# A change to a kernel

A Trainium2 kernel in Tile. Each change is traced through the code before it is run; then its result is given, and at the end why.

## The inputs

From the reference program:

~~~python
D_MODEL = 1024
BATCH = 1
SEQ = 4096
DEPTH = 1
D_MIX = D_MODEL
NORM_EPS = 1e-6
GLA_HEADS = 4
GLA_DK = 64
GLA_DV = 128
GLA_KW = GLA_HEADS * GLA_DK
GLA_VW = GLA_HEADS * GLA_DV
GLA_GATE_RANK = 16
GLA_TAU = 16.0
GLA_CHUNK = 64
RWKV_HEAD = 64
RWKV_W = D_MIX - GLA_VW
RWKV_HEADS = RWKV_W // RWKV_HEAD
RWKV_DECAY_RANK = 64
RWKV_A_RANK = 64
RWKV_GN_EPS = 64e-5
GLA_SPLITS = (GLA_KW, GLA_KW, GLA_VW, GLA_GATE_RANK, GLA_VW)
RWKV_SHIFT_SPLITS = (RWKV_W, RWKV_W, RWKV_W, RWKV_DECAY_RANK, RWKV_A_RANK)
GLA_IN = sum(GLA_SPLITS)
RWKV_SHIFT_W = sum(RWKV_SHIFT_SPLITS)
RWKV_IN = RWKV_SHIFT_W + RWKV_W
IN_WIDTH = GLA_IN + RWKV_IN
kernel_name = "hymba_gla_rwkv7_hybrid"
_drawn_inputs = setup_inputs
def setup_inputs(seed: int = 0) -> dict:
    key = jax.random.key(seed)
    ks = jax.random.split(key, 20)
    n = jax.random.normal
    L = DEPTH
    return {
        "x": n(ks[0], (BATCH, SEQ, D_MODEL), jnp.float32),
        "norm_w": 1.0 + 0.05 * n(ks[1], (L, D_MODEL), jnp.float32),
        "w_in": n(ks[2], (L, D_MODEL, IN_WIDTH), jnp.float32) * D_MODEL ** -0.5,
        "gla_gate_up": n(ks[3], (L, GLA_GATE_RANK, GLA_KW), jnp.float32) * GLA_GATE_RANK ** -0.5,
        "gla_gate_bias": 0.1 * n(ks[4], (L, GLA_KW), jnp.float32),
        "gla_norm_w": 1.0 + 0.05 * n(ks[5], (L, GLA_DV), jnp.float32),
        "rwkv_mu": jax.random.uniform(ks[6], (L, RWKV_SHIFT_W), jnp.float32),
        "rwkv_w0": jax.random.uniform(ks[7], (L, RWKV_W), jnp.float32, -6.0, -1.0),
        "rwkv_w_up": 0.1 * n(ks[8], (L, RWKV_DECAY_RANK, RWKV_W), jnp.float32),
        "rwkv_a0": 0.1 * n(ks[9], (L, RWKV_W), jnp.float32),
        "rwkv_a_up": 0.1 * n(ks[10], (L, RWKV_A_RANK, RWKV_W), jnp.float32),
        "rwkv_k_k": 0.85 + 0.05 * n(ks[11], (L, RWKV_W), jnp.float32),
        "rwkv_k_a": 1.0 + 0.05 * n(ks[12], (L, RWKV_W), jnp.float32),
        "rwkv_r_k": 0.1 * n(ks[13], (L, RWKV_HEADS, RWKV_HEAD), jnp.float32),
        "rwkv_ln_w": 1.0 + 0.05 * n(ks[14], (L, RWKV_W), jnp.float32),
        "rwkv_ln_b": 0.02 * n(ks[15], (L, RWKV_W), jnp.float32),
        "w_out": n(ks[16], (L, D_MIX, D_MODEL), jnp.float32) * D_MIX ** -0.5,
        "final_norm_w": 1.0 + 0.05 * n(ks[17], (D_MODEL,), jnp.float32),
    }
def setup_inputs(seed=0):
    import zlib
    import numpy as np
    out = dict(_drawn_inputs(seed))
    spreads = {}
    factors = {'gla_gate_bias': 3.511,
     'gla_norm_w': 2.685,
     'rwkv_w_up': 4.182,
     'rwkv_a0': 4.006,
     'rwkv_k_k': 3.057,
     'rwkv_k_a': 2.926,
     'rwkv_ln_w': 3.357,
     'rwkv_ln_b': 7.878}
    for name, (base, spread) in spreads.items():
        noise = np.random.default_rng([zlib.crc32(name.encode()), seed]).standard_normal(out[name].shape)
        drawn = base * np.exp(spread * noise) if base else spread * noise
        out[name] = __import__('jax').numpy.asarray(drawn.astype(out[name].dtype))
    for name, factor in factors.items():
        out[name] = (out[name] * factor).astype(out[name].dtype)
    return out
~~~

## The kernel

This version passes the check below.

~~~python
import math
from contextlib import ExitStack
import concourse.bass as bass
import concourse.tile as tile
from concourse import bass_isa, mybir
from concourse.masks import make_identity
from concourse._compat import with_exitstack
F32 = mybir.dt.float32
F16 = mybir.dt.float16
I32 = mybir.dt.int32
U8 = mybir.dt.uint8
AF = mybir.ActivationFunctionType
ALU = mybir.AluOpType
AX = mybir.AxisListType
PSUM = bass.MemoryType.PSUM
DRAM = bass.MemoryType.DRAM
P = 128
DM = 1024
KT = 8
TB = 512
C = 64
NW = {"r": 4, "g": 3, "o": 2}
NSA = 1
NXR = 2
NEWTON = {"a": "a", "g": "a", "c": "c"}
NM = {"g": 5, "r": 5}
STEP = 4
LAG = 2.3
XL = 0.0
PB = {"inr": 1, "ing": 1, "ino": 1, "ch": 1, "y": 1, "ab": 2, "g": 1}
NC = TB // C
DECAY = math.exp(-0.5)
W_WA = 0
W_R, W_RK, W_RV, W_RG = 1, 5, 9, 13
W_Q, W_K, W_V, W_GG = 17, 19, 21, 25
NWT = 29
PK_MU = 0
PK_W0 = 13
PK_A0 = 17
PK_KK = 21
PK_KA = 25
PK_RK = 29
PK_LW = 33
PK_LB = 37
PK_GB = 41
PK_GN = 43
PK_NW = 44
PK_FN = 52
NPK = 60
CK_BONES = 0
CK_GONES = 32
CK_C64 = 64
CK_MC = 128
CK_MG = 256
CK_SM = 384
CK_GM = 896
NCK = 1408
@with_exitstack
def hymba_kernel(ctx, tc, xT, wt, wg, wo, wua, gup, pk, ck, out):
    nc = tc.nc
    nc.scalar.preload_act_table_set("exp_and_others")
    NT = out.shape[1]
    NB = NT // TB
    one = ctx.enter_context(tc.tile_pool(name="one", bufs=1))
    wp = ctx.enter_context(tc.tile_pool(name="wp", bufs=1))
    big = ctx.enter_context(tc.tile_pool(name="big", bufs=1))
    un = ctx.enter_context(tc.tile_pool(name="un", bufs=1))
    rt = ctx.enter_context(tc.tile_pool(name="rt", bufs=1))
    dr = ctx.enter_context(tc.tile_pool(name="dr", bufs=1, space=DRAM))
    psp = ctx.enter_context(tc.tile_pool(name="psp", bufs=1, space=PSUM))
    TABLES = ("pkt", "scl", "invs", "hinv", "mu_s", "omu_s", "carry", "wosc", "woinv", "gnh")
    now = [0.0]
    streams = []
    ready, used, busy = {}, {}, {}
    def parts(ap):
        if ap.tensor.name.rsplit("_", 1)[0] in TABLES:
            return []
        if ap.space == DRAM:
            return [(ap.tensor.name, 0)]
        a = ap.start_partition()
        return [(ap.tensor.name, h) for h in range(a // 64, (a + ap.shape[0] - 1) // 64 + 1)]
    def place(eng, t, d):
        q = busy.setdefault(eng, [])
        while q and q[0][1] < now[0] - 100:
            q.pop(0)
        i = 0
        for i, (a, e) in enumerate(q):
            if t + d <= a:
                break
            t = max(t, e)
        else:
            i = len(q)
        q.insert(i, (t, t + d))
        return t
    def account(eng, out, ins, d, lag):
        rdy = lambda k: (lambda r: r[0] - 0.1 if r[1] == eng and eng in "VSG" else r[0])(ready.get(k, (0.0, "")))
        t = max([0.0] + [rdy(k) for a in ins for k in parts(a)]
                + [used.get(k, 0.0) for k in parts(out)]
                + [rdy(k) for k in parts(out) if eng != "T"])
        if eng == "T":
            t = max(t, now[0])
            now[0] = t + d
        else:
            t = place(eng, t, d)
        for a in ins:
            for k in parts(a):
                used[k] = max(used.get(k, 0.0), t + d + 0.1)
        for k in parts(out):
            ready[k] = (t + d + lag, eng)
    RATE = {"V": (0.07, 1 / 960), "S": (0.2, 1 / 1400), "G": (0.07, 1.6 / 960)}
    class Engine:
        def __init__(self, name, eng):
            self.name, self.eng = name, eng
        def __getattr__(self, op):
            f = getattr(self.eng, op)
            def call(*a, **kw):
                aps = [x for x in list(a) + list(kw.values()) if isinstance(x, bass.AP)]
                if aps:
                    o, ins = aps[0], aps[1:]
                    n = max(math.prod(x.shape) // max(x.shape[0], 1) for x in aps)
                    if self.name == "T":
                        r = ins[-1] if op == "matmul" else ins[0]
                        n = math.prod(r.shape) // r.shape[0] if op == "matmul" else r.shape[0]
                        account("T", o, ins, n * (4 if r.dtype == F32 else 1) / 2400, 0.25)
                    elif self.name == "D":
                        b = math.prod(o.shape) * (2 if o.dtype == F16 else 4)
                        account("D", o, ins, max(0.06, b / 3.6e5), LAG)
                    else:
                        fix, per = RATE[self.name]
                        account(self.name, o, ins, fix + n * per, 0.2)
                return f(*a, **kw)
            return call
    def after(*what):
        t = 0.0
        for x in what:
            if isinstance(x, tuple):
                r = ring.get((x[0], F32))
                for i in range(x[1] if r else 0):
                    y = r[1][(r[0] + i) % len(r[1])]
                    t = max([t] + [used.get(k, 0.0) for k in parts(y)])
            else:
                t = max([t] + [ready.get(k, (0.0, ""))[0] for k in parts(x)])
        return t
    def spawn(gen, prio):
        streams.append([prio, 0.0, None, gen])
    def run():
        while streams:
            can = [s for s in streams if s[2] is None or s[2]()]
            go = [s for s in can if s[1] <= now[0]]
            if not go:
                now[0] = min(s[1] for s in can)
                continue
            s = min(go, key=lambda s: s[0])
            try:
                y = next(s[3])
            except StopIteration:
                streams.remove(s)
                continue
            s[1], s[2] = (now[0], y) if callable(y) else (y, None)
    V, S, G, T, D = (Engine(n, e) for n, e in (("V", nc.vector), ("S", nc.scalar), ("G", nc.gpsimd), ("T", nc.tensor), ("D", nc.sync)))
    ring = {}
    def sb(pool, shape, dt, tag, bufs=1):
        key = (tag, dt)
        if key not in ring:
            ring[key] = [0, [pool.tile(shape, dt, tag=f"{tag}_{i}", name=f"{tag}_{i}") for i in range(bufs)]]
        r = ring[key]
        t = r[1][r[0] % len(r[1])]
        r[0] += 1
        return t
    def tmp():
        return sb(rt, [P, TB], F32, "xr", NXR)
    f4 = lambda t: t.rearrange("p (c t) -> p c t", c=4)
    f3 = lambda t: t.rearrange("p (c t) -> p c t", c=NC)
    xp = [[sb(big, [P, 2, 2, TB], F16, f"x16_{i}_{k}") for k in range(KT // 2)] for i in range(2)]
    x16 = [[x[k // 2][:, k % 2] for k in range(KT)] for x in xp]
    mfree = {k: [sb(big, [P, TB], F32, f"mg{k}{i}") for i in range(n)] for k, n in NM.items()}
    xfirst = (mfree["g"] + mfree["r"])[:KT]
    wot = lambda: sb(wp, [P, 2, KT, P], F16, "wo", NW["o"])
    for k in range(KT):
        D.dma_start(xfirst[k], xT[P * k:P * k + P, 0:TB])
    pkt = sb(one, [P, NPK], F32, "pkt")
    D.dma_start(pkt, pk)
    bones = sb(one, [P, 32], F32, "bones")
    gones = sb(one, [P, 32], F32, "gones")
    c64 = sb(one, [P, 64], F32, "c64")
    smask = sb(one, [P, TB], U8, "smask")
    gmask = sb(one, [P, TB], U8, "gmask")
    D.dma_start(bones, ck[:, CK_BONES:CK_BONES + 32])
    D.dma_start(gones, ck[:, CK_GONES:CK_GONES + 32])
    D.dma_start(c64, ck[:, CK_C64:CK_C64 + 64])
    for m_, o_ in ((smask, CK_SM), (gmask, CK_GM)):
        mt = tmp()
        D.dma_start(mt, ck[:, o_:o_ + TB])
        V.tensor_copy(m_, mt)
    mtmp = tmp().rearrange("p (a i) -> p a i", a=4)[:, 0:2]
    D.dma_start(mtmp, ck[:, CK_MC:CK_MC + 256].rearrange("p (m i) -> p m i", m=2))
    mc = sb(one, [P, 4, P], U8, "mc")
    mg = sb(one, [P, 4, P], U8, "mg")
    for i in range(4):
        V.tensor_copy(mc[:, i, :], mtmp[:, 0, :])
        V.tensor_copy(mg[:, i, :], mtmp[:, 1, :])
    ident = sb(one, [P, P], F32, "ident")
    make_identity(nc, ident)
    wuat = sb(one, [P, 512], F32, "wuat")
    D.dma_start(wuat, wua)
    gupt = sb(one, [P, 256], F32, "gupt")
    G.memset(gupt, 0.0)
    for g in range(4):
        D.dma_start(gupt[32 * g:32 * g + 16, :], gup)
    half_p = sb(one, [P, 12], F32, "half_p")
    V.tensor_scalar_mul(half_p, pkt[:, PK_W0:PK_W0 + 12], 0.5)
    hka = sb(one, [P, 8], F32, "hka")
    V.tensor_scalar_mul(hka[:, 0:4], pkt[:, PK_KA:PK_KA + 4], 0.5)
    V.tensor_scalar(hka[:, 4:8], pkt[:, PK_KA:PK_KA + 4], -0.5, 1.0, ALU.mult, ALU.add)
    omu = sb(one, [P, 13], F32, "omu")
    V.tensor_scalar(omu, pkt[:, PK_MU:PK_MU + 13], -1.0, 1.0, ALU.mult, ALU.add)
    mu_s = sb(one, [P, 13], F32, "mu_s")
    omu_s = sb(one, [P, 13], F32, "omu_s")
    invs = sb(one, [P, 32], F32, "invs")
    hinv = sb(one, [P, 32], F32, "hinv")
    carry = sb(one, [P, 13], F32, "carry")
    V.memset(carry, 0.0)
    gnh = sb(one, [P, 4], F32, "gnh")
    Sst = [sb(one, [P, 64], F32, f"Sst{p}") for p in range(4)]
    Gst = [sb(one, [P, P], F32, f"Gst{j}") for j in range(2)]
    for t in Sst + Gst:
        G.memset(t, 0.0)
    NBUF = 2
    De = [sb(un, [P, NC, P], F32, f"De{i}") for i in range(NBUF)]
    Do = [sb(un, [P, NC, P], F32, f"Do{i}") for i in range(NBUF)]
    Nb = [sb(un, [P, NC, P], F32, f"Nb{i}") for i in range(NBUF)]
    TT = [sb(un, [P, NC, 64], F32, f"TT{i}") for i in range(NBUF)]
    SC = [sb(un, [P, 4, P], F32, f"SC{i}") for i in range(1)]
    for i in range(NBUF):
        G.memset(De[i], 0.0)
        V.memset(Do[i], 0.0)
        G.memset(Nb[i], 0.0)
        V.memset(TT[i], 0.0)
    G.memset(SC[0], 0.0)
    def pow2(mx, s_out, i_out):
        b = sb(rt, [P, 4], F32, "pw", 4)
        V.tensor_scalar_max(b[:, 0:1], mx, 1e-30)
        V.tensor_scalar(b[:, 1:2].bitcast(I32), b[:, 0:1].bitcast(I32), 0x7F800000, None, ALU.bitwise_and)
        V.tensor_scalar(s_out.bitcast(I32), b[:, 1:2].bitcast(I32), -1.0, float(268 << 23), ALU.mult, ALU.add)
        V.tensor_scalar(i_out.bitcast(I32), b[:, 1:2].bitcast(I32), float(-(14 << 23)), None, ALU.add)
    def absmax_scale(src, s_out, i_out):
        m = sb(rt, [P, 2], F32, "am", 4)
        V.tensor_reduce(m[:, 0:1], src, op=ALU.max, axis=AX.XY if len(src.shape) == 3 else AX.X, apply_absolute_value=True)
        G.partition_all_reduce(m[:, 1:2], m[:, 0:1], P, bass_isa.ReduceOp.absmax)
        pow2(m[:, 1:2], s_out, i_out)
    raws = [xp[1][i].rearrange("p k a t -> p (k a t)").bitcast(F32).rearrange("p (k t) -> p k t", k=KT) for i in range(4)]
    hls = [wot(), wot()]
    wdr = [dr.tile([2, P, KT, P], F16, tag=f"wdr{i}", name=f"wdr{i}") for i in range(NWT + KT)]
    wgs = sb(one, [P, 2, KT, 32], F16, "wgs")
    scl = sb(one, [P, 40], F32, "scl")
    wosc = sb(one, [P, KT], F32, "wosc")
    woinv = sb(one, [P, KT], F32, "woinv")
    nwx = sb(one, [P, 10], F32, "nwx")
    split_done = set()
    def split(src, sc, h, l):
        S.activation(h, src, AF.Copy, scale=sc)
        V.scalar_tensor_tensor(l, src, sc, h, ALU.mult, ALU.subtract)
    def get_w(i, st="g"):
        if i not in split_done:
            yield lambda: i in split_done
        if st == "o":
            if done["W"] < NWT + KT:
                yield lambda: done["W"] == NWT + KT
            w = wot()
            w = [w[:, 0], w[:, 1]]
        else:
            w = [sb(wp, [P, KT, P], F16, "w" + st, NW[st]) for _ in range(2)]
        for a in range(2):
            D.dma_start(w[a], wdr[i][a])
        return w
    def load_raw(n, i):
        D.dma_start(raws[n % 4], wt[i] if i < NWT else wo[i - NWT])
    def split_w(n, i):
        raw, hl = raws[n % 4], hls[n % 2]
        if i >= NWT:
            k = i - NWT
            absmax_scale(raw, wosc[:, k:k + 1], woinv[:, k:k + 1])
            split(raw, wosc[:, k:k + 1], hl[:, 0], hl[:, 1])
        else:
            iv = invs[:, i:i + 1]
            absmax_scale(raw, scl[:, i:i + 1], iv)
            split(raw, scl[:, i:i + 1], hl[:, 0], hl[:, 1])
            V.tensor_scalar(iv, iv, nwx[:, 9:10], 0.125 if W_Q <= i < W_K else 1.0, ALU.mult, ALU.mult)
            if W_R <= i < W_RG or i == W_WA:
                j = i - 1 if i else 12
                V.tensor_tensor(mu_s[:, j:j + 1], pkt[:, j:j + 1], iv, ALU.mult)
                V.tensor_tensor(omu_s[:, j:j + 1], omu[:, j:j + 1], iv, ALU.mult)
            elif i >= W_GG or W_RG <= i < W_Q:
                V.tensor_scalar_mul(hinv[:, i:i + 1], iv, 0.5)
                if i >= W_GG:
                    h = i - W_GG
                    V.tensor_tensor(gnh[:, h:h + 1], hinv[:, i:i + 1], pkt[:, PK_GN:PK_GN + 1], ALU.mult)
        D.dma_start(wdr[i].rearrange("a p k t -> p a (k t)"), hl.rearrange("p a k t -> p a (k t)"))
        split_done.add(i)
        done["W"] += 1
    def w_order():
        a = [W_WA] + [w + p for p in range(4) for w in (W_RK, W_R, W_RV, W_RG)]
        g = [x for j in range(2) for x in (W_K + j, W_Q + j, W_V + 2 * j, W_V + 2 * j + 1, W_GG + 2 * j, W_GG + 2 * j + 1)]
        o = []
        while a or g:
            o += a[:3] + g[:2]
            a, g = a[3:], g[2:]
        return o + [NWT + n for n in range(KT)]
    def newton(src, mul, add, mx, st):
        v = sb(rt, [P, P], F32, "nv" + NEWTON[st])
        y = sb(rt, [P, P], F32, "ny" + st)
        t = sb(rt, [P, P], F32, "nt" + NEWTON[st])
        if mx is not None:
            V.tensor_scalar_max(v, src, mx)
        else:
            V.tensor_scalar(v, src, mul, add, ALU.mult, ALU.add)
        V.tensor_scalar(t.bitcast(I32), v.bitcast(I32), 1, None, ALU.logical_shift_right)
        V.tensor_scalar(y.bitcast(I32), t.bitcast(I32), -1.0, float(0x5F1FFFF9), ALU.mult, ALU.add)
        for a, c in ((-0.703952253, 1.681913948), (-0.5, 1.5000003)):
            V.tensor_tensor(t, y, y, ALU.mult)
            V.scalar_tensor_tensor(t, t, a, v, ALU.mult, ALU.mult)
            V.scalar_tensor_tensor(y, t, c, y, ALU.add, ALU.mult)
        return y
    def stat_mm(ps, ones, src):
        for g in range(4):
            T.matmul(ps[32 * g:32 * g + 32, 0:P], lhsT=ones, rhs=src[:, P * g:P * g + P], start=True, stop=True)
    def bcast(rows, heads, o, st):
        d = sb(dr, [heads, 4, P], F32, "bcd" + st, 2)
        if heads == 2:
            D.dma_start(d.rearrange("h g t -> g h t"), rows[0:P:16])
        else:
            D.dma_start(d[0], rows[0:P:32])
        n = P // heads
        D.dma_start(o, d.rearrange("h g t -> h (g t)").unsqueeze(1).broadcast_to((heads, n, TB)))
    def pbank(tag):
        return sb(psp, [P, TB], F32, tag, PB[tag])
    def x_block(b):
        acc = sb(rt, [P, TB], F32, "xacc")
        for k in range(KT):
            xr = sb(rt, [P, TB], F32, "xr", NXR)
            if b > 0:
                D.dma_start(xr, xT[P * k:P * k + P, TB * b:TB * b + TB])
            x = xr if b > 0 else xfirst[k]
            if k == 0:
                S.activation(acc, x, AF.Square)
            else:
                S.activation(xr, x, AF.Square)
                (G if b > 0 else V).tensor_tensor(acc, acc, xr, ALU.add)
        yield after(acc, ("ino", 1))
        ps = pbank("ino")
        stat_mm(ps, gones, acc)
        y = newton(ps[:, 0:P], 1.0 / DM, 1e-6, None, "g")
        rb = sb(rt, [P, TB], F32, "xacc")
        bcast(y, 1, rb, "x")
        xs = x16[b % 2]
        for k in range(KT):
            if b > 0:
                t = sb(rt, [P, TB], F32, "xr", NXR)
                D.dma_start(t, xT[P * k:P * k + P, TB * b:TB * b + TB])
            else:
                t = xfirst[k]
            V.scalar_tensor_tensor(t, t, nwx[:, k:k + 1], rb, ALU.mult, ALU.mult)
            S.copy(xs[k][:, 0, :], t)
            V.tensor_tensor(xs[k][:, 1, :], t, xs[k][:, 0, :], ALU.subtract)
        yield now[0]
    def proj(w, xs, st="g"):
        yield after(w[0], xs[STEP - 1], ("in" + st, 1))
        ps = pbank("in" + st)
        for n, (a, c) in enumerate(((0, 0), (0, 1), (1, 0))):
            for k in range(KT):
                if k % STEP == 0 and n + k > 0:
                    yield after(w[a], xs[k + STEP - 1])
                T.matmul(ps, lhsT=w[a][:, k, :], rhs=xs[k][:, c, :], start=(n == 0 and k == 0), stop=(n == 2 and k == KT - 1))
        return ps
    def shift(ps, j, o):
        a = sb(rt, [P, TB + 1], F32, "sa", NSA)
        S.copy(a[:, 0:1], carry[:, j:j + 1])
        S.activation(a[:, 1:TB + 1], ps, AF.Copy, scale=mu_s[:, j:j + 1])
        V.scalar_tensor_tensor(o, ps, omu_s[:, j:j + 1], a[:, 0:TB], ALU.mult, ALU.add)
        S.copy(carry[:, j:j + 1], a[:, TB:TB + 1])
        return o
    lo, hi = slice(0, 64), slice(64, 128)
    def rwkv_ab(u, p, b, xs, WA):
        de, do, nb, tt = De[u % NBUF], Do[u % NBUF], Nb[u % NBUF], TT[u % NBUF]
        cs_ = slice(P * p, P * p + P)
        tA = lambda tag, n=1: sb(rt, [P, TB], F32, tag, n)
        rk = shift((yield from proj((yield from get_w(W_RK + p, "r")), xs, "r")), 4 + p, tA("rk"))
        rn = tA("rn")
        S.activation(rn, rk, AF.Square, scale=pkt[:, PK_KK + p:PK_KK + p + 1])
        yield after(("ab", 1))
        pz = pbank("ab")
        T.matmul(pz, lhsT=wuat[0:64, cs_], rhs=WA[0:64, :], start=True, stop=True)
        E = tA("E")
        S.activation(E, pz, AF.Tanh, scale=0.5, bias=half_p[:, p:p + 1])
        G.tensor_scalar(E, E, 0.5, 0.5, ALU.mult, ALU.add)
        V.tensor_tensor_scan(E, smask, E, 0.0, ALU.mult, ALU.add)
        EP = sb(rt, [P, NC, C + 1], F32, "EP", 1)
        G.memset(EP[:, :, 0:1], 1.0)
        S.activation(EP[:, :, 1:C + 1], f3(E), AF.Exp, scale=-DECAY)
        S.activation(E, E, AF.Exp, scale=DECAY)
        EM = f3(E)
        PC = sb(rt, [P, NC, 1], F32, "PC", 3)
        V.tensor_copy(PC, EP[:, :, C:C + 1])
        yield after(("ab", 1))
        pa = pbank("ab")
        T.matmul(pa, lhsT=wuat[64:128, cs_], rhs=WA[64:128, :], start=True, stop=True)
        ta = tA("ta")
        S.activation(ta, pa, AF.Tanh, scale=0.5, bias=half_p[:, 4 + p:5 + p])
        kf = tA("kf")
        G.tensor_scalar(kf, ta, hka[:, p:p + 1], hka[:, 4 + p:5 + p], ALU.mult, ALU.add)
        V.tensor_tensor(kf, kf, rk, ALU.mult)
        yield after(rn, ("ab", 1))
        pst = pbank("ab")
        stat_mm(pst, bones, rn)
        bcast(newton(pst[:, 0:P], None, None, 1e-24, "a"), 2, rn, "a")
        V.scalar_tensor_tensor(rn, rk, pkt[:, PK_KK + p:PK_KK + p + 1], rn, ALU.mult, ALU.mult)
        V.scalar_tensor_tensor(ta, ta, 1.0, rn, ALU.add, ALU.mult)
        r = shift((yield from proj((yield from get_w(W_R + p, "r")), xs, "r")), p, tA("r"))
        bk = sb(un, [P, NC, P], F32, "bk", 2)
        yield lambda: done["C"] >= u - 1
        for q_, d_ in ((lo, de), (hi, do)):
            V.tensor_tensor(d_[q_, :, 64:128], f3(r)[q_], EP[q_, :, 1:C + 1], ALU.mult)
        for q_, ob, ok in ((lo, lo, hi), (hi, hi, lo)):
            V.tensor_tensor(bk[q_, :, ok], f3(kf)[q_], EM[q_], ALU.mult)
        V.scalar_tensor_tensor(r, r, pkt[:, PK_RK + p:PK_RK + p + 1], kf, ALU.mult, ALU.mult)
        for q_, d_ in ((lo, de), (hi, do)):
            V.tensor_tensor(d_[q_, :, 0:64], f3(rn)[q_], EP[q_, :, 0:C], ALU.mult)
        for q_, ob, ok in ((lo, lo, hi), (hi, hi, lo)):
            V.scalar_tensor_tensor(bk[q_, :, ob], f3(ta)[q_], -0.5, EM[q_], ALU.mult, ALU.mult)
        v = shift((yield from proj((yield from get_w(W_RV + p, "r")), xs, "r")), 8 + p, tA("v"))
        yield after(r, ("ab", 1))
        pst = pbank("ab")
        stat_mm(pst, bones, r)
        brow = sb(rt, [P, P], F32, "brow", 1)
        S.copy(brow, pst[:, 0:P])
        bv = tA("bv", 2)
        bcast(brow, 2, bv, "b")
        V.tensor_tensor(bv, bv, v, ALU.mult)
        yield after(bk, de, do, ("ab", 2))
        for c0 in range(0, NC, 4):
            pe = f4(pbank("ab"))
            po = f4(pbank("ab"))
            for i in range(4):
                T.matmul(pe[:, i, :], lhsT=bk[0:64, c0 + i, :], rhs=de[0:64, c0 + i, :], start=True, stop=True)
                T.matmul(po[:, i, :], lhsT=bk[64:128, c0 + i, :], rhs=do[64:128, c0 + i, :], start=True, stop=True)
            cc = slice(c0, c0 + 4)
            V.copy_predicated(nb[0:64, cc, :], mc[0:64], pe[0:64])
            V.copy_predicated(nb[64:128, cc, :], mc[64:128], po[64:128])
            V.copy_predicated(de[64:128, cc, :], mc[64:128], pe[64:128])
            V.copy_predicated(do[0:64, cc, :], mc[0:64], po[0:64])
            yield after(("ab", 2))
        F = sb(rt, [P, 1024], F32, "f4", 1).rearrange("p (k t) -> p k t", k=32)
        nd = sb(dr, [4, NC, 32, 32], F32, "nd", 2)
        for q in range(4):
            h = 32 * (q % 2)
            D.dma_start(nd[q].rearrange("c j i -> j c i"), nb[32 * q:32 * q + 32, :, h:h + 32])
        D.dma_start(F, nd.rearrange("q c j i -> (q c) (j i)").unsqueeze(0).broadcast_to((4, 32, 1024)))
        Tc = sb(rt, [P, 8, 32], F32, "Tc", 1)
        tm = sb(rt, [P, 8, 32], F32, "tm", 1)
        G.memset(Tc, 0.0)
        for g in range(4):
            G.memset(Tc[32 * g:32 * g + 32].rearrange("p m i -> p (m i)")[:, g:256:36], 1.0)
        for j in range(31):
            m, w = j // 4 + 1, 31 - j
            G.tensor_tensor(tm[:, :m, :w], Tc[:, :m, j:j + 1].broadcast_to((P, m, w)),
                            F[:, j:j + 1, j + 1:].broadcast_to((P, m, w)), ALU.mult)
            G.tensor_tensor(Tc[:, :m, j + 1:], Tc[:, :m, j + 1:], tm[:, :m, :w], ALU.add)
        td = sb(dr, [8, 4, 32, 32], F32, "td", 2)
        for g in range(4):
            D.dma_start(td[:, g].rearrange("m q i -> q m i"), Tc[32 * g:32 * g + 32])
        for q in range(4):
            h = 32 * (q % 2)
            D.dma_start(tt[32 * q:32 * q + 32, :, h:h + 32],
                              td[:, :, NC * q:NC * q + NC].rearrange("m g c i -> (m g) c i"))
        for c0 in range(0, NC, 4):
            yield after(("ab", 1))
            pt = f4(pbank("ab"))
            for i in range(4):
                T.transpose(pt[:, i, :], bk[:, c0 + i, :], ident)
            S.copy(bk[:, c0:c0 + 4, :], pt)
        yield after(v, ("ab", 1))
        sv = sb(un, [P, NC, 2, 64], F32, "sv", 2)
        pv = pbank("ab").rearrange("p (c t) -> p c t", c=NC)
        for c in range(NC):
            t_ = slice(C * c, C * c + C)
            T.matmul(pv[64:128, c, :], lhsT=v[0:64, t_], rhs=c64[0:64, :], start=True, stop=True)
            T.matmul(pv[0:64, c, :], lhsT=v[64:128, t_], rhs=c64[64:128, :], start=True, stop=True)
        S.copy(sv[64:128, :, 0, :], pv[64:128])
        S.copy(sv[0:64, :, 1, :], pv[0:64])
        i = W_RG + p
        pg = yield from proj((yield from get_w(i, "r")), xs, "r")
        tg = tA("rgs", 2)
        S.activation(tg, pg, AF.Tanh, scale=hinv[:, i:i + 1])
        V.scalar_tensor_tensor(tg, tg, 1.0, pg, ALU.add, ALU.mult)
        units[u] = (de, do, nb, tt, sv, bk, PC, bv, tg)
        done["A"] += 1
    def rwkv_c(p, b, mgt, st_):
        de, do, nb, tt, sv, bkt, PC, bv, tg = st_
        Ta = sb(rt, [P, NC, 32], F32, "Ta", 1)
        Vs = sb(rt, [P, NC, 32], F32, "Vs", 1)
        yield after(tt, nb)
        for q0 in (0, 64):
            V.transpose(Ta[q0:q0 + 32], tt[q0:q0 + 32, :, 0:32])
        yield after(Ta, ("y", 1))
        pl = pbank("y").rearrange("p (a c t) -> p a c t", a=2, c=NC)
        for c in range(NC):
            for q0 in (0, 64):
                T.matmul(pl[q0 + 32:q0 + 64, 0, c, :], lhsT=nb[q0:q0 + 32, c, 32:64], rhs=Ta[q0:q0 + 32, c, :],
                         start=True, stop=True)
        for q0 in (0, 64):
            V.tensor_copy(Vs[q0 + 32:q0 + 64], pl[q0 + 32:q0 + 64, 0])
        yield after(Vs)
        for c in range(NC):
            for q0 in (0, 64):
                T.matmul(pl[q0:q0 + 32, 1, c, :], lhsT=Vs[q0 + 32:q0 + 64, c, :], rhs=tt[q0 + 32:q0 + 64, c, 32:64],
                         start=True, stop=True)
        for q0 in (0, 64):
            S.copy(tt[q0:q0 + 32, :, 32:64], pl[q0:q0 + 32, 1])
        yield after(tt, bkt, sv, ("y", 1))
        py = pbank("y").rearrange("p (c t) -> p c t", c=NC)
        st = Sst[p]
        S.copy(sv[0:64, 0, 0, :], st[0:64])
        V.tensor_copy(sv[64:128, 0, 1, :], st[64:128])
        dd = ((lo, de, 0), (hi, do, 1))
        for c in range(NC):
            pc = pbank("ch").rearrange("p (a t) -> p a t", a=8)
            for q_, d_, e in dd:
                T.matmul(pc[q_, 0, :], lhsT=d_[:, c, 0:64], rhs=sv[:, c, e, :], start=True, stop=True)
            us = sb(rt, [P, 64], F32, "us", 2)
            S.copy(us, pc[:, 0, :])
            for q_, d_, e in dd:
                T.matmul(py[q_, c, :], lhsT=sv[:, c, e, :], rhs=d_[:, c, 64:128], start=True, stop=False)
            psd = sb(rt, [P, 64], F32, "psd", 2)
            for q_, d_, e in dd:
                S.activation(psd[q_], sv[q_, c, e, :], AF.Copy, scale=PC[q_, c])
            yield after(us) + XL
            for q_, d_, e in dd:
                T.matmul(pc[q_, 1, :], lhsT=tt[q_, c, :], rhs=us[q_], start=True, stop=True)
            S.copy(sv[lo, c, 0, :], pc[lo, 1, :])
            S.copy(sv[hi, c, 1, :], pc[hi, 1, :])
            yield after(sv) + XL
            for q_, d_, e in dd:
                T.matmul(pc[q_, 2, :], lhsT=bkt[:, c, q_], rhs=sv[:, c, e, :], start=True, stop=True)
            for q_, d_, e in dd:
                T.matmul(py[q_, c, :], lhsT=sv[q_, c, e, :], rhs=nb[q_, c, 64:128], start=False, stop=True)
            for q_, d_, e in dd:
                dst = sv[q_, c + 1, e, :] if c < NC - 1 else st[q_]
                V.scalar_tensor_tensor(dst, pc[q_, 2, :], PC[q_, c], psd[q_], ALU.mult, ALU.add)
            yield after(sv, ("ch", 1)) + XL
        y = sb(rt, [P, TB], F32, "cy")
        rs = sb(rt, [P, TB], F32, "crs")
        S.copy(y, py.rearrange("p c t -> p (c t)"))
        S.activation(rs, y, AF.Square)
        yield after(rs, ("ch", 1))
        pst = pbank("ch")
        stat_mm(pst, bones, rs)
        bcast(newton(pst[:, 0:P], 1.0 / 64, 64e-5, None, "c"), 2, rs, "c")
        V.tensor_tensor(y, y, rs, ALU.mult)
        V.scalar_tensor_tensor(y, y, pkt[:, PK_LW + p:PK_LW + p + 1], bv, ALU.mult, ALU.add)
        i = W_RG + p
        G.tensor_scalar(y, y, pkt[:, PK_LB + p:PK_LB + p + 1], hinv[:, i:i + 1], ALU.add, ALU.mult)
        yield lambda: len(mfree["r"]) > 0
        mgt[4 + p] = mfree["r"].pop(0)
        V.tensor_tensor(mgt[4 + p], y, tg, ALU.mult)
        absmax(mgt, 4 + p)
        done["C"] += 1
    def gla_lr(xs):
        yield after(wgs, xs[KT - 1], ("g", 1))
        pr = pbank("g")
        for n, (a, c) in enumerate(((0, 0), (0, 1), (1, 0))):
            for k in range(2):
                for g in range(4):
                    T.matmul(pr[32 * g:32 * g + 32, :], lhsT=wgs[:, a, 2 * g + k, :], rhs=xs[2 * g + k][:, c, :],
                             start=(n == 0 and k == 0), stop=(n == 2 and k == 1))
                yield now[0]
        glr = sb(rt, [P, TB], F32, "glr")
        S.activation(glr, pr, AF.Copy, scale=invs[:, NWT:NWT + 1])
        return glr
    gla = {}
    def gla_proj(j, b, xs):
        n = 2 * b + j
        tG = lambda tag, n=1: sb(rt, [P, TB], F32, tag, n)
        g = gla[n] = {}
        i = W_K + j
        pkk = yield from proj((yield from get_w(i)), xs)
        yield lambda: done["GE"] > n
        ki = g["ki"] = f4(tG("ki"))
        V.scalar_tensor_tensor(ki, f4(pkk), invs[:, i:i + 1], g["bc"], ALU.mult, ALU.mult)
        i = W_Q + j
        pq = yield from proj((yield from get_w(i)), xs)
        qi = g["qi"] = f4(tG("qi"))
        V.scalar_tensor_tensor(qi, f4(pq), invs[:, i:i + 1], g["ep"], ALU.mult, ALU.mult)
        vt = g["vt"] = sb(un, [P, 4, 2 * P], F32, "vt", 1)
        for m in range(2):
            i = W_V + 2 * j + m
            w = yield from get_w(i)
            yield after(w[0], w[1], ("ing", 1))
            ps = f4(pbank("ing"))
            for t in range(4):
                for m_, (a, c) in enumerate(((0, 0), (0, 1), (1, 0))):
                    for k in range(KT):
                        T.matmul(ps[:, t, :], lhsT=xs[k][:, c, P * t:P * t + P], rhs=w[a][:, k, :],
                                 start=(m_ == 0 and k == 0), stop=(m_ == 2 and k == KT - 1))
                    if t < 3 or m_ < 2:
                        yield now[0]
            S.activation(vt[:, :, P * m:P * m + P], ps, AF.Copy, scale=invs[:, i:i + 1])
        done["GV"] += 1
        for e in range(2):
            i = W_GG + 2 * j + e
            pg = yield from proj((yield from get_w(i)), xs)
            yield lambda: done["GH"] >= 2 * n + e - 1
            tg = g[e] = tG("gg", 2)
            S.activation(tg, pg, AF.Tanh, scale=hinv[:, i:i + 1])
            V.scalar_tensor_tensor(tg, tg, 1.0, pg, ALU.add, ALU.mult)
            done["GG"] += 1
    def gla_pair(j, b, mgt, glr):
        n = 2 * b + j
        tG = lambda tag, n=1: sb(rt, [P, TB], F32, tag, n)
        gb = pkt[:, PK_GB + j:PK_GB + j + 1]
        yield after(glr, ("g", 1))
        pz = pbank("g")
        T.matmul(pz, lhsT=gupt[:, P * j:P * j + P], rhs=glr, start=True, stop=True)
        bc, ep = tG("gbc"), tG("gep")
        V.tensor_scalar(bc, pz, gb, 0.0, ALU.add, ALU.min)
        S.activation(ep, pz, AF.Abs, bias=gb)
        S.activation(ep, ep, AF.Exp, scale=-1.0)
        S.activation(ep, ep, AF.Ln, bias=1.0)
        G.tensor_tensor(bc, bc, ep, ALU.subtract)
        V.tensor_tensor_scan(bc, gmask, bc, 0.0, ALU.mult, ALU.add)
        bc, ep = f4(bc), f4(ep)
        nm = sb(rt, [P, 4, 4], F32, "nm", 2)
        mid = bc[:, :, 63:64].rearrange("p c o -> p (c o)")
        G.tensor_scalar(nm[:, 0], mid, -1.0 / 16, None, ALU.mult)
        G.tensor_scalar(nm[:, 1], mid, 1.0 / 16, None, ALU.mult)
        S.activation(nm[:, 2], mid, AF.Exp, scale=1.0 / 16)
        for c in range(4):
            S.activation(ep[:, c], bc[:, c], AF.Exp, scale=1.0 / 16, bias=nm[:, 0, c:c + 1])
            S.activation(bc[:, c], bc[:, c], AF.Exp, scale=-1.0 / 16, bias=nm[:, 1, c:c + 1])
        V.tensor_copy(nm[:, 3], ep[:, :, P - 1:P].rearrange("p c o -> p (c o)"))
        V.tensor_tensor(nm[:, 2, 1:4], nm[:, 2, 1:4], nm[:, 3, 0:3], ALU.mult)
        yield lambda: n in gla
        g = gla[n]
        g["bc"], g["ep"] = bc, ep
        done["GE"] += 1
        yield lambda: done["GV"] > n
        ki, qi, vt = g["ki"], g["qi"], g["vt"]
        kt, sm = bc, ep
        yield after(ki, ("g", 1))
        pt = f4(pbank("g"))
        for c in range(4):
            T.transpose(pt[:, c, :], ki[:, c, :], ident)
        S.copy(kt, pt)
        yield after(kt, vt, ("g", 1))
        pd = f4(pbank("g"))
        for c in range(4):
            for e in range(2):
                q_ = slice(64 * e, 64 * e + 64)
                T.matmul(pd[q_, c, :], lhsT=kt[:, c, q_], rhs=vt[:, c, P * e:P * e + P], start=True, stop=True)
        gs = Gst[j]
        t = gs
        for c in range(4):
            S.activation(sm[:, c], t, AF.Copy, scale=nm[:, 2, c:c + 1])
            o = sb(rt, [P, P], F32, "gt", 2)
            V.scalar_tensor_tensor(o, t, nm[:, 2, c:c + 1], pd[:, c, :], ALU.mult, ALU.add)
            t = o
        S.activation(gs, t, AF.Copy, scale=nm[:, 3, 3:4])
        for e in range(2):
            h = 2 * j + e
            q_ = slice(64 * e, 64 * e + 64)
            yield after(qi, ki, ("g", 1))
            sc = SC[0]
            pp = f4(pbank("g"))
            for c in range(4):
                T.matmul(pp[:, c, :], lhsT=ki[q_, c, :], rhs=qi[q_, c, :], start=True, stop=True)
            V.copy_predicated(sc, mg, pp)
            yield after(sc, sm, vt, ("g", 1))
            po = f4(pbank("g"))
            for c in range(4):
                T.matmul(po[:, c, :], lhsT=vt[:, c, P * e:P * e + P], rhs=sc[:, c, :], start=True, stop=False)
                T.matmul(po[:, c, :], lhsT=sm[q_, c, :], rhs=qi[q_, c, :], start=False, stop=True)
            o, rs = tG("go"), tG("grs")
            S.copy(o, po.rearrange("p c t -> p (c t)"))
            S.activation(rs, o, AF.Square)
            yield after(rs, ("g", 1))
            pst = pbank("g")
            stat_mm(pst, gones, rs)
            bcast(newton(pst[:, 0:P], 1.0 / P, 1e-6, None, "g"), 1, rs, "g")
            V.scalar_tensor_tensor(o, o, gnh[:, h:h + 1], rs, ALU.mult, ALU.mult)
            yield lambda: len(mfree["g"]) > 0 and done["GG"] > 2 * n + e
            mgt[h] = mfree["g"].pop(0)
            V.tensor_tensor(mgt[h], o, g[e], ALU.mult)
            absmax(mgt, h)
            done["GH"] += 1
        gla.pop(n)
    def absmax(mgt, k):
        V.tensor_reduce(mgt[KT][:, k:k + 1], mgt[k], op=ALU.max, axis=AX.X, apply_absolute_value=True)
    def out_block(b, mgt):
        am = sb(rt, [P, 4], F32, "oam", 2)
        absmax_scale(mgt[KT], am[:, 0:1], am[:, 1:2])
        mh = x16[b % 2]
        for k in range(KT):
            S.activation(mh[k][:, 0, :], mgt[k], AF.Copy, scale=am[:, 0:1])
            V.scalar_tensor_tensor(mh[k][:, 1, :], mgt[k], am[:, 0:1], mh[k][:, 0, :], ALU.mult, ALU.subtract)
        acc = sb(rt, [P, TB], F32, "xacc")
        for n in range(KT):
            w = yield from get_w(NWT + n, "o")
            ps = yield from proj(w, mh, "o")
            iv = sb(rt, [P, 1], F32, "iv", 4)
            V.tensor_tensor(iv, am[:, 1:2], woinv[:, n:n + 1], ALU.mult)
            xr = sb(rt, [P, TB], F32, "xr", NXR)
            D.dma_start(xr, xT[P * n:P * n + P, TB * b:TB * b + TB])
            V.scalar_tensor_tensor(mgt[n], ps, iv, xr, ALU.mult, ALU.add)
            if n == 0:
                S.activation(acc, mgt[n], AF.Square)
            else:
                S.activation(xr, mgt[n], AF.Square)
                G.tensor_tensor(acc, acc, xr, ALU.add)
        yield after(acc, ("ino", 1))
        pst = pbank("ino")
        stat_mm(pst, gones, acc)
        rs = sb(rt, [P, TB], F32, "xacc")
        bcast(newton(pst[:, 0:P], 1.0 / DM, 1e-6, None, "g"), 1, rs, "g")
        for n in range(KT):
            V.scalar_tensor_tensor(mgt[n], mgt[n], pkt[:, PK_FN + n:PK_FN + n + 1], rs, ALU.mult, ALU.mult)
            D.dma_start(out[P * n:P * n + P, TB * b:TB * b + TB], mgt[n])
            mfree["g" if n < 4 else "r"].append(mgt[n])
        yield now[0]
    done = dict.fromkeys(("A", "C", "G", "GE", "GV", "GG", "GH", "O", "X", "W"), 0)
    absmax_scale(pkt[:, PK_NW:PK_NW + KT], nwx[:, 8:9], nwx[:, 9:10])
    V.tensor_scalar(nwx[:, 0:KT], pkt[:, PK_NW:PK_NW + KT], nwx[:, 8:9], 1.0 / 32, ALU.mult, ALU.mult)
    V.tensor_scalar_mul(nwx[:, 9:10], nwx[:, 9:10], 32.0)
    raw = sb(rt, [P, 1024], F32, "f4", 1).rearrange("p (k t) -> p k t", k=KT)[:, :, 0:16]
    D.dma_start(raw, wg)
    iv = invs[:, NWT:NWT + 1]
    absmax_scale(raw, scl[:, NWT:NWT + 1], iv)
    V.tensor_tensor(iv, iv, nwx[:, 9:10], ALU.mult)
    G.memset(wgs, 0.0)
    split(raw, scl[:, NWT:NWT + 1], wgs[:, 0, :, 0:16], wgs[:, 1, :, 0:16])
    units = {}
    mgts = [[None] * KT + [sb(one, [P, KT], F32, f"mxs{b % 3}")] for b in range(NB)]
    def stream_w():
        o = w_order()
        for n in range(4):
            load_raw(n, o[n])
        for n, i in enumerate(o):
            split_w(n, i)
            if n + 4 < len(o):
                load_raw(n + 4, o[n + 4])
            yield after(hls[n % 2])
    def stream_x():
        for b in range(NB):
            yield lambda: done["O"] >= b - 1 and (b == 0 or done["A"] > 4 * b - 4 and done["W"] == NWT + KT)
            yield from x_block(b)
            done["X"] += 1
    def stream_a():
        for b in range(NB):
            yield lambda: done["X"] > b
            xs = x16[b % 2]
            WA = shift((yield from proj((yield from get_w(W_WA, "r")), xs, "r")), 12, sb(rt, [P, TB], F32, "wa"))
            S.activation(WA[0:64, :], WA[0:64, :], AF.Tanh)
            for p in range(4):
                yield from rwkv_ab(4 * b + p, p, b, xs, WA)
    def stream_c():
        for u in range(4 * NB):
            yield lambda: done["A"] > u
            yield from rwkv_c(u % 4, u // 4, mgts[u // 4], units.pop(u))
    def stream_p():
        for b in range(NB):
            yield lambda: done["X"] > b
            for j in range(2):
                yield lambda: done["GH"] >= 4 * b + 2 * j
                yield from gla_proj(j, b, x16[b % 2])
    def stream_g():
        for b in range(NB):
            yield lambda: done["X"] > b
            glr = yield from gla_lr(x16[b % 2])
            for j in range(2):
                yield from gla_pair(j, b, mgts[b], glr)
            done["G"] += 1
    def stream_o():
        for b in range(NB):
            yield lambda: done["C"] >= 4 * b + 4 and done["G"] > b and done["X"] >= min(b + 2, NB)
            yield from out_block(b, mgts[b])
            done["O"] += 1
    with tc.manual_schedule(engines={mybir.EngineType.PE}):
        for prio, gen in enumerate((stream_c(), stream_g(), stream_a(), stream_x(), stream_o(), stream_p(), stream_w())):
            spawn(gen, prio)
        run()
def _layout(d):
    import numpy as np
    f = lambda n: np.asarray(d[n])[0]
    x = np.asarray(d["x"])[0]
    w = f("w_in")
    RW = 1552
    cols = [np.r_[RW + 1536:RW + 1664]]
    for o in (RW, RW + 512, RW + 1024, RW + 1664):
        cols += [np.arange(o + P * p, o + P * p + P) for p in range(4)]
    for o, n in ((0, 2), (256, 2), (512, 4), (1040, 4)):
        cols += [np.arange(o + P * p, o + P * p + P) for p in range(n)]
    kp = lambda a: np.ascontiguousarray(a.reshape(KT, P, a.shape[1]).transpose(1, 0, 2))
    wt = np.stack([kp(w[:, c]) for c in cols])
    wg = kp(w[:, 1024:1040])
    wo = np.stack([kp(f("w_out")[:, P * n:P * n + P]) for n in range(KT)])
    wua = np.concatenate([f("rwkv_w_up"), f("rwkv_a_up")], 0)
    col = lambda a: np.asarray(a).reshape(-1, P).T
    mu = f("rwkv_mu")
    pk = np.concatenate([col(mu[:1536]), col(mu[1536:]), col(f("rwkv_w0")), col(f("rwkv_a0")), col(f("rwkv_k_k")),
                         col(f("rwkv_k_a")), col(f("rwkv_r_k")), col(f("rwkv_ln_w")), col(f("rwkv_ln_b")),
                         col(f("gla_gate_bias")), col(f("gla_norm_w")), col(f("norm_w")),
                         col(d["final_norm_w"])], 1)
    i = np.arange(P)
    ck = np.zeros((P, NCK), np.float32)
    ck[:64, CK_BONES] = 1
    ck[64:, CK_BONES + 16] = 1
    ck[:, CK_GONES] = 1
    ck[:, CK_C64:CK_C64 + 64] = np.tile(np.eye(64) - 1.0 / 64, (2, 1))
    j, t = i[:, None] % 64, np.arange(64)[None]
    ck[:, CK_MC:CK_MC + 64] = t > j
    ck[:, CK_MC + 64:CK_MC + 128] = t >= j
    ck[:, CK_MG:CK_MG + 128] = i[None] >= i[:, None]
    ck[:, CK_SM:CK_SM + TB] = np.arange(TB) % C != 0
    ck[:, CK_GM:CK_GM + TB] = np.arange(TB) % P != 0
    return {"xT": x.T, "wt": wt, "wg": wg, "wo": wo, "wua": wua, "gup": f("gla_gate_up"), "pk": pk, "ck": ck}
def kernel(**inputs):
    import numpy as _np
    import concourse.bacc as _bacc
    import concourse.tile as _tile
    from concourse import mybir as _mybir
    from concourse.bass_utils import run_bass_kernel_spmd as _run
    nc = _bacc.Bacc("TRN2", target_bir_lowering=False, num_devices=1)
    arrays, args = {}, []
    for name, a in _layout(inputs).items():
        a = _np.ascontiguousarray(a)
        arrays[f"in_{name}_dram"] = a
        args.append(nc.dram_tensor(f"in_{name}_dram", a.shape, _mybir.dt.from_np(a.dtype), kind="ExternalInput").ap())
    nt = inputs["x"].shape[1]
    args.append(nc.dram_tensor("out_0_dram", (DM, nt), F32, kind="ExternalOutput").ap())
    with _tile.TileContext(nc, schedule_with_timeline_sim=True) as tc:
        hymba_kernel(tc, *args)
    r = _run(nc, [arrays], core_ids=[0])
    got = r.results[0]["out_0_dram"]
    return _np.ascontiguousarray(got.T)[None]
~~~

## The check

Each version is built for the chip and then run in the instruction-level simulator with its race detector on. The run must end, and the outputs must be finite and agree with the reference within bounds. A version can fail by a data race, a semaphore race, a deadlock, NaN or inf, wrong values, a read of memory that it has not written, or a refusal by the build. The simulator fills memory that was never written with NaN and refuses most reads of bytes that still belong to an earlier tile. Tile gives a tile its slot at its first write; tiles of one tag take their slots in the order in which the code first writes them, while other ready work may be reordered; a deadlock over slots is found when the kernel is built. The race detector takes semaphore waits and drains, with what follows from them, as order. Queue order serves between TensorE's matmuls and transposes, except in the row-tile case below; on another engine it does not order a compute instruction's write after an earlier compute instruction's read, whatever the distance. It also counts as data races, when nothing orders them, two engines on one PSUM bank and 32-partition quadrant, reads included; two matmuls from different row tiles of one tiling mode into one bank and quadrant; and two Pool instructions in which different Q7 cores both read or both write the same 16 partitions, the cores being counted from each operand's start partition. A wait on an engine's compute instruction covers its earlier compute instructions. Most reads of SBUF or PSUM bytes last written under another tensor's name are refused, padding included.

## Change 1, to the kernel above

~~~diff
--- before.py
+++ after.py
@@ -180,6 +180,8 @@
         D.dma_start(xfirst[k], xT[P * k:P * k + P, 0:TB])
     pkt = sb(one, [P, NPK], F32, "pkt")
     D.dma_start(pkt, pk)
+    mc = sb(one, [P, 4, P], U8, "mc")
+    mg = sb(one, [P, 4, P], U8, "mg")
     bones = sb(one, [P, 32], F32, "bones")
     gones = sb(one, [P, 32], F32, "gones")
     c64 = sb(one, [P, 64], F32, "c64")
@@ -188,17 +190,6 @@
     D.dma_start(bones, ck[:, CK_BONES:CK_BONES + 32])
     D.dma_start(gones, ck[:, CK_GONES:CK_GONES + 32])
     D.dma_start(c64, ck[:, CK_C64:CK_C64 + 64])
-    for m_, o_ in ((smask, CK_SM), (gmask, CK_GM)):
-        mt = tmp()
-        D.dma_start(mt, ck[:, o_:o_ + TB])
-        V.tensor_copy(m_, mt)
-    mtmp = tmp().rearrange("p (a i) -> p a i", a=4)[:, 0:2]
-    D.dma_start(mtmp, ck[:, CK_MC:CK_MC + 256].rearrange("p (m i) -> p m i", m=2))
-    mc = sb(one, [P, 4, P], U8, "mc")
-    mg = sb(one, [P, 4, P], U8, "mg")
-    for i in range(4):
-        V.tensor_copy(mc[:, i, :], mtmp[:, 0, :])
-        V.tensor_copy(mg[:, i, :], mtmp[:, 1, :])
     ident = sb(one, [P, P], F32, "ident")
     make_identity(nc, ident)
     wuat = sb(one, [P, 512], F32, "wuat")
@@ -321,9 +312,9 @@
             V.scalar_tensor_tensor(t, t, a, v, ALU.mult, ALU.mult)
             V.scalar_tensor_tensor(y, t, c, y, ALU.add, ALU.mult)
         return y
-    def stat_mm(ps, ones, src):
+    def stat_mm(ps, ones, src, first=True, last=True):
         for g in range(4):
-            T.matmul(ps[32 * g:32 * g + 32, 0:P], lhsT=ones, rhs=src[:, P * g:P * g + P], start=True, stop=True)
+            T.matmul(ps[32 * g:32 * g + 32, 0:P], lhsT=ones, rhs=src[:, P * g:P * g + P], start=first, stop=last)
     def bcast(rows, heads, o, st):
         d = sb(dr, [heads, 4, P], F32, "bcd" + st, 2)
         if heads == 2:
@@ -336,19 +327,25 @@
         return sb(psp, [P, TB], F32, tag, PB[tag])
     def x_block(b):
         acc = sb(rt, [P, TB], F32, "xacc")
+        if b == 0:
+            ps = pbank("ino")
         for k in range(KT):
             xr = sb(rt, [P, TB], F32, "xr", NXR)
             if b > 0:
                 D.dma_start(xr, xT[P * k:P * k + P, TB * b:TB * b + TB])
             x = xr if b > 0 else xfirst[k]
-            if k == 0:
+            if b == 0:
+                S.activation(xr, x, AF.Square)
+                stat_mm(ps, gones, xr, k == 0, k == KT - 1)
+            elif k == 0:
                 S.activation(acc, x, AF.Square)
             else:
                 S.activation(xr, x, AF.Square)
-                (G if b > 0 else V).tensor_tensor(acc, acc, xr, ALU.add)
-        yield after(acc, ("ino", 1))
-        ps = pbank("ino")
-        stat_mm(ps, gones, acc)
+                G.tensor_tensor(acc, acc, xr, ALU.add)
+        if b > 0:
+            yield after(acc, ("ino", 1))
+            ps = pbank("ino")
+            stat_mm(ps, gones, acc)
         y = newton(ps[:, 0:P], 1.0 / DM, 1e-6, None, "g")
         rb = sb(rt, [P, TB], F32, "xacc")
         bcast(y, 1, rb, "x")
@@ -362,6 +359,7 @@
             V.scalar_tensor_tensor(t, t, nwx[:, k:k + 1], rb, ALU.mult, ALU.mult)
             S.copy(xs[k][:, 0, :], t)
             V.tensor_tensor(xs[k][:, 1, :], t, xs[k][:, 0, :], ALU.subtract)
+        done["X0"] += 1
         yield now[0]
     def proj(w, xs, st="g"):
         yield after(w[0], xs[STEP - 1], ("in" + st, 1))
@@ -725,7 +723,7 @@
             D.dma_start(out[P * n:P * n + P, TB * b:TB * b + TB], mgt[n])
             mfree["g" if n < 4 else "r"].append(mgt[n])
         yield now[0]
-    done = dict.fromkeys(("A", "C", "G", "GE", "GV", "GG", "GH", "O", "X", "W"), 0)
+    done = dict.fromkeys(("A", "C", "G", "GE", "GV", "GG", "GH", "O", "X", "X0", "W"), 0)
     absmax_scale(pkt[:, PK_NW:PK_NW + KT], nwx[:, 8:9], nwx[:, 9:10])
     V.tensor_scalar(nwx[:, 0:KT], pkt[:, PK_NW:PK_NW + KT], nwx[:, 8:9], 1.0 / 32, ALU.mult, ALU.mult)
     V.tensor_scalar_mul(nwx[:, 9:10], nwx[:, 9:10], 32.0)
@@ -738,10 +736,22 @@
     split(raw, scl[:, NWT:NWT + 1], wgs[:, 0, :, 0:16], wgs[:, 1, :, 0:16])
     units = {}
     mgts = [[None] * KT + [sb(one, [P, KT], F32, f"mxs{b % 3}")] for b in range(NB)]
+    def masks():
+        for m_, o_ in ((smask, CK_SM), (gmask, CK_GM)):
+            mt = tmp()
+            D.dma_start(mt, ck[:, o_:o_ + TB])
+            V.tensor_copy(m_, mt)
+        mtmp = tmp().rearrange("p (a i) -> p a i", a=4)[:, 0:2]
+        D.dma_start(mtmp, ck[:, CK_MC:CK_MC + 256].rearrange("p (m i) -> p m i", m=2))
+        for i in range(4):
+            V.tensor_copy(mc[:, i, :], mtmp[:, 0, :])
+            V.tensor_copy(mg[:, i, :], mtmp[:, 1, :])
     def stream_w():
         o = w_order()
         for n in range(4):
             load_raw(n, o[n])
+        yield lambda: done["X0"] > 0
+        masks()
         for n, i in enumerate(o):
             split_w(n, i)
             if n + 4 < len(o):
~~~

### Trace

1. The diff, hunk by hunk.
- Hunk 1: the `sb` calls for `mc` and `mg` (U8, [128, 4, 128], tags `mc_0`, `mg_0`) move above `bones`.
- Hunk 2: the mask loading block (three `tmp()` draws from ring `xr`, three DMAs, ten `V.tensor_copy`) is removed from the prologue.
- Hunk 3: `stat_mm` takes `first` and `last` for `start` and `stop`, both defaulting to True.
- Hunk 4: for `b == 0`, `x_block` takes bank `ino` first, squares each `xfirst[k]` into `xr` and accumulates with `stat_mm` over k; `acc` is drawn and not touched. For `b > 0` the adds are on G.
- Hunk 5: `done["X0"] += 1` before the last `yield` of `x_block`.
- Hunk 6: key `X0` is added to `done`.
- Hunk 7: the mask block returns as `masks()`, called in `stream_w` after `yield lambda: done["X0"] > 0`.

2. Hunks 1 and 3. `mc` and `mg` keep their sizes, and a slot is given at first write, so the earlier `tile()` call alters nothing. All other callers of `stat_mm` pass three arguments and keep `start=True, stop=True`.

3. What a ring is here. `sb` creates its tiles once, with `tag=f"{tag}_{i}"`, and then hands the same objects round. `xr_0` and `xr_1` are two persistent tiles, `xacc_0` is one, `ino_0` is one PSUM tile of [128, 512] fp32, one 2 KiB bank. Reuse is therefore tracked as read and write dependencies on one tile in trace order. What has to be checked is the trace order of the generators.

4. Generator order at start. Priorities: c 0, g 1, a 2, x 3, o 4, p 5, w 6. Streams c, g and a each yield a condition that is false. Stream x yields `done["O"] >= b - 1 and (b == 0 or ...)`; with b = 0 this is 0 >= -1, true. `run` finds x in `can` with time `now[0]`, and 3 < 4, so x is resumed at once. With `b == 0` the body now has no `yield` until the end, so all of `x_block(0)` is traced in one step, `X0` becomes 1, and it yields `now[0]`. Resumed, it sets `done["X"] = 1` and parks on block 1, which needs `done["W"] == 37`. Can stream w stall on `X0`? No: `X0` is already 1 before w first runs.

5. Who runs before `masks()`? After `X` = 1: stream g enters `gla_lr`, which reads `wgs` and `xs` and no mask. If it runs on, `gla_pair` yields `after(glr, ("g", 1))` and then traces `V.tensor_tensor_scan(bc, gmask, bc, ...)`, a read of `gmask` that is not gated on any weight split. Is this read traced before `V.tensor_copy(m_, mt)` writes `gmask`?

6. Running the clock. `now[0]` moves only on T instructions or when `go` is empty. The stat matmuls of block 0 set `now[0]` to the end of the last one, call it t0. `gla_lr` first yields `after(wgs, xs[KT - 1], ("g", 1))`. `xs[7]` is a view of `x16_0_3`, whose ready time in the model follows `newton` on `ps` (ready t0 + 0.25), two `bcast` DMAs of `LAG` 2.3 each, and the scale and copy chain. That time is at least t0 + 4.85, so g is not in `go`. Stream a blocks in `get_w` on `i in split_done`. Stream o yields a false condition. Stream p passes two true conditions and blocks in `get_w`. None issues a T instruction, so `now[0]` stays t0. Stream w, with time 0.0, is then the only member of `go`: it issues four `load_raw`, yields the true `X0` condition with `s[1] = now[0]`, is picked again, and traces `masks()` followed by the first `split_w`. All four masks are written in trace order before g resumes. `smask` and `mc` are read in `rwkv_ab`, behind `split_done`, and `mg` later than `gmask` in `gla_pair`. The line `yield after(wgs, xs[KT - 1], ("g", 1))` holds the reader back.

7. The accumulation in `ino_0`. For k = 0 and g = 0..3: output `ps[32g:32g+32, 0:128]`, `start=True`. The Trainium skill, "PSUM — Partial Sum Buffer", states that a first matmul clears the written-bits of the whole bank only on the 32-partition quadrants it writes, and that groups in different quadrants of one bank are independent. Here g = 0 clears quadrant 0, g = 1 quadrant 1, and so on; M = 32 fills exactly one quadrant. For k = 1..6 the flags are both False, and columns 0:128 of each quadrant have their bits set, so each adds. For k = 7 `stop=True`. Could another `start` into `ino` fall between? The loop has no `yield`, and the next user of `ino` is traced later. All 32 matmuls contract over 128 partitions, so they share one row tile.

8. The value. `gones` has column 0 all ones and 31 zero columns. Row 32g, column t receives the sum over k and over partitions of x² for token 128g + t, the same quantity that `acc` gave. The other rows hold 0, as before, and `newton` adds 1e-6 to them, which stays finite. `bcast` reads `rows[0:P:32]`. Only the fp32 summation order differs. Operands are fp32 SBUF for both `lhsT` and `rhs`, output fp32 PSUM.

9. The `xr` ring in block 0. With the three prologue draws gone, k = 0 takes `xr_0`, k = 1 `xr_1`, k = 7 `xr_1`. At k = 0 `S.activation(xr, x, AF.Square)` now writes `xr_0` in full before the four matmuls read it. At k = 2 the write of `xr_0` follows TensorE reads from k = 0, a cross-engine dependency on one tile that Tile covers with a semaphore. `xfirst[k]` is read by S and later overwritten by V, unchanged in kind.

10. `xacc_0` in block 0. `acc` and `rb` are the same tile object. Its first write is now the second DMA of `bcast`, over all [128, 512], and its first read is the `scalar_tensor_tensor` after it. No tile is left without a writer.

11. `masks()` on the ring. Draws 8, 9, 10 give `xr_0`, `xr_1`, `xr_0`. Each is written by DMA and read by V with no `yield` between; `mtmp` writes and reads the same 256 columns. No stream holds an `xr` tile across a yield at that point. The ring parity for later blocks shifts by nothing, since the total of three draws is kept. The data dependencies of the new DMAs on the sync queue point only to instructions traced earlier, so no cycle forms, although TensorE order is fixed by the trace.

12. Weighing. No space is added, no operand is new in kind, and the `b > 0` path is the old one. The riskiest new access is the read of `gmask` in `gla_pair`, which the `after(wgs, xs[KT - 1], ...)` yield in `gla_lr` places behind `masks()`; next is the four-quadrant accumulation, closed by `start=first` on k = 0 for each quadrant. The version is expected to pass.

Verdict before the run: it passes the check (chance of passing: 90 in 100).

### Result

The version read memory that it had not written, or went out of bounds.

~~~text
RuntimeError: Attempt to read data for sbuf tensor gnh_0_140 (id: 43) accessed memory that's uninitialized
~~~

## Trying a fix

The message names `gnh_0`, the [128, 4] table, read unwritten; it names neither column nor reader. Column h is written only in `split_w` for `W_GG + h`, and read only by `gla_pair`, before its wait on `done["GG"]`. The earlier wait, `done["GV"] > n`, proves only the `W_V` splits; `w_order` puts `W_R + 1`, `W_RV + 1` and `W_RG + 1` between `W_V + 1` and `W_GG`, and the `after` yields name no split. Dropping `yield after(acc, ("ino", 1))` for block 0 and holding `stream_w` on `X0` traces all of `x_block(0)` before the first split, likely letting the reader overtake the writer. The repair must put the split first in trace order. `done["GG"] > 2 * n + e` follows `get_w(W_GG + h)`; adding `after(gnh)` would not help, since the ready time of a tile not yet written is 0.0.

~~~diff
--- before.py
+++ after.py
@@ -684,6 +684,6 @@
             stat_mm(pst, gones, rs)
             bcast(newton(pst[:, 0:P], 1.0 / P, 1e-6, None, "g"), 1, rs, "g")
+            yield lambda: len(mfree["g"]) > 0 and done["GG"] > 2 * n + e
             V.scalar_tensor_tensor(o, o, gnh[:, h:h + 1], rs, ALU.mult, ALU.mult)
-            yield lambda: len(mfree["g"]) > 0 and done["GG"] > 2 * n + e
             mgt[h] = mfree["g"].pop(0)
             V.tensor_tensor(mgt[h], o, g[e], ALU.mult)
~~~

`GG` passes `2 * n + e` only after `get_w` saw `W_GG + h` in `split_done`, and `split_w` writes `gnh` before adding it. The same condition already preceded the pop, so no new wait cycle arises: `gla_proj` asks only `done["GH"] >= 2 * n + e - 1`. Across the yield only `go_0` and `grs_0` are held, both private to `stream_g`. No space is added. Other split tables are read behind `get_w`; a second hidden ordering fault remains the main risk. Chance of passing: 90 in 100.

The patched version passed the check.

The pass confirms that tracing the `gnh` read behind the `GG` wait suffices; the patched version was not run on a chip, and the clock account stays unmeasured. This is a cure: the multiply merely also waits for a free `mfree["g"]` tile. Corrections: "proves only the `W_V` splits" is false, as `W_K` and `W_Q` come first; "only `go_0` and `grs_0` are held" is false, as for `e` = 0 `ki`, `qi`, `vt`, `sm` are too. "`gla_proj` asks only" is false as well: it also asks `done["GE"] > n`, but `gla_pair` counts that before this point, so no cycle follows.

## Why change 1 failed

The rule comes from the code: dependencies follow trace order, so a read traced before its writer sees unwritten bytes. The old kernel was protected only by the model clock: `stream_w` began splitting at `x_block(0)`'s first yield, early enough for the write to be traced first. No condition tied the two. A chip would likely scale a GLA head of block 0 by stale SBUF bytes (not run).

The trace in hindsight. No step visited `gnh`. Step 5 asked "Who runs before `masks()`?" and step 6 checked only the four masks. The change also puts every `split_w` later in the trace, as `x_block(0)` now yields only at its end; `X0` is already 1 when `stream_w` first runs. `split_w` writes the tables `scl`, `invs`, `hinv`, `mu_s`, `omu_s`, `gnh`, `wosc` and `woinv`; the trace never checked that readers in other streams sit behind `split_done`. Matching each column to its gate shows the exception: the other columns that `split_w` writes and such streams read are read there after `get_w` of their weight or a `done` count that follows it, while `gnh[:, h:h + 1]` was read one line above its gate. The patched version swaps those two lines.

Step 4 noted that the middle yield was gone but asked only whether w stalls. Step 12 ranked `gmask` riskiest, and its expectation of a pass was false.

To carry over. When a change delays a producer generator in a kernel whose trace order comes from a model clock, list every tile that producer writes and check that each reader is traced after the write, by the order of the code or by a condition yield that proves the write. An `after` yield proves nothing about a tile not yet written, since its ready time is then 0.0.
